# A change to a kernel

A Trainium2 kernel in Tile for eight cores. Each change is traced through the code before it is run; then its result is given, and at the end why.

## The inputs

From the reference program:

~~~python
D_MODEL = 1024
BATCH = 1
SEQ = 1024
DEPTH = 1
N_META = 16
CHUNK = 128
META_PAD = (-N_META) % CHUNK
RET_HEADS = 8
RET_DK = 64
RET_DV = 128
RET_QK_W = RET_HEADS * RET_DK
RET_V_W = RET_HEADS * RET_DV
MLA_HEADS = 8
MLA_Q_RANK = 384
MLA_KV_RANK = 256
MLA_NOPE = 64
MLA_ROPE = 32
MLA_DV = 64
MLA_QK = MLA_NOPE + MLA_ROPE
D_FF = ((-(-8 * D_MODEL // 3) + 255) // 256) * 256
ROPE_BASE = 10000.0
RMS_EPS = 1e-6
GN_EPS = 1e-5
SPLIT_SIZES = (RET_QK_W, RET_QK_W, RET_V_W, RET_V_W, MLA_Q_RANK, MLA_KV_RANK, MLA_ROPE, D_MODEL, D_MODEL)
SPLIT_IDX = tuple(int(s) for s in np.cumsum(SPLIT_SIZES)[:-1])
D_IN = int(sum(SPLIT_SIZES))
kernel_name = "hybrid_retention_mla_gated_encoder"
_drawn_inputs = setup_float32
def setup_float32(seed: int = 0) -> dict:
    key = jax.random.key(0)
    ks = jax.random.split(key, 24)
    f32 = jnp.float32
    def nrm(k, shape, fan_in):
        return jax.random.normal(k, shape, f32) * (fan_in ** -0.5)
    def gain(k, shape):
        return 1.0 + 0.02 * jax.random.normal(k, shape, f32)
    h_idx = jnp.arange(RET_HEADS, dtype=f32)
    gamma = 1.0 - 2.0 ** (-5.0 - h_idx)
    decay_base = jnp.log(-jnp.log(gamma))
    return {
        'x': jax.random.normal(ks[0], (BATCH, SEQ, D_MODEL), f32),
        'meta_tokens': jax.random.normal(ks[1], (N_META, D_MODEL), f32),
        'norm_mix_w': gain(ks[2], (DEPTH, D_MODEL)),
        'w_in': nrm(ks[3], (DEPTH, D_MODEL, D_IN), D_MODEL),
        'ret_decay_fwd': decay_base[None] + 0.05 * jax.random.normal(ks[4], (DEPTH, RET_HEADS), f32),
        'ret_decay_bwd': decay_base[None] + 0.05 * jax.random.normal(ks[5], (DEPTH, RET_HEADS), f32),
        'ret_gn_w': gain(ks[6], (DEPTH, RET_V_W)),
        'w_ret_out': nrm(ks[7], (DEPTH, RET_V_W, D_MODEL), RET_V_W),
        'mla_q_norm_w': gain(ks[8], (DEPTH, MLA_Q_RANK)),
        'w_uq': nrm(ks[9], (DEPTH, MLA_Q_RANK, MLA_HEADS * MLA_QK), MLA_Q_RANK),
        'mla_kv_norm_w': gain(ks[10], (DEPTH, MLA_KV_RANK)),
        'w_uk': nrm(ks[11], (DEPTH, MLA_KV_RANK, MLA_HEADS * MLA_NOPE), MLA_KV_RANK),
        'w_uv': nrm(ks[12], (DEPTH, MLA_KV_RANK, MLA_HEADS * MLA_DV), MLA_KV_RANK),
        'w_mla_out': nrm(ks[13], (DEPTH, MLA_HEADS * MLA_DV, D_MODEL), MLA_HEADS * MLA_DV),
        'w_o': nrm(ks[14], (DEPTH, D_MODEL, D_MODEL), D_MODEL),
        'norm_ffn_w': gain(ks[15], (DEPTH, D_MODEL)),
        'w_ffn_gate': nrm(ks[16], (DEPTH, D_MODEL, D_FF), D_MODEL),
        'w_ffn_up': nrm(ks[17], (DEPTH, D_MODEL, D_FF), D_MODEL),
        'w_ffn_down': nrm(ks[18], (DEPTH, D_FF, D_MODEL), D_FF),
        'norm_final_w': gain(ks[19], (D_MODEL,)),
    }
def setup_float32(seed=0):
    import zlib
    import numpy as np
    out = dict(_drawn_inputs(seed))
    spreads = {}
    factors = {'norm_mix_w': 3.718,
     'ret_gn_w': 7.971,
     'mla_q_norm_w': 8.0,
     'mla_kv_norm_w': 8.0,
     'norm_ffn_w': 12.805,
     'norm_final_w': 8.057}
    for name, (base, spread) in spreads.items():
        noise = np.random.default_rng([zlib.crc32(name.encode()), seed]).standard_normal(out[name].shape)
        drawn = base * np.exp(spread * noise) if base else spread * noise
        out[name] = __import__('jax').numpy.asarray(drawn.astype(out[name].dtype))
    for name, factor in factors.items():
        out[name] = (out[name] * factor).astype(out[name].dtype)
    return out
def setup_inputs():
    return {k: jnp.asarray(v).astype(jnp.bfloat16) for k, v in setup_float32(0).items()}
~~~

## The kernel

This version passes the check below.

~~~python
from contextlib import ExitStack
import numpy as np
import concourse.bass as bass
from concourse import mybir
F32, BF, FP16 = mybir.dt.float32, mybir.dt.bfloat16, mybir.dt.float16
AF, OP, AX = mybir.ActivationFunctionType, mybir.AluOpType, mybir.AxisListType
GROUP = [list(range(8))]
T, D, FF, NM = 1024, 1024, 2816, 16
SC = 96.0 ** -0.5
def input_shard_spec():
    m = ("core_a", "core_b", "hbm")
    return {
        "x": (None, m, None),
        "w_uq": (None, None, m),
        "w_uk": (None, None, m),
        "w_uv": (None, None, m),
        "ret_decay_fwd": (None, m),
        "ret_decay_bwd": (None, m),
        "ret_gn_w": (None, m),
    }
def rope_table(dim):
    half = dim // 2
    inv = (10000.0 ** (-np.arange(half, dtype=np.float32) / half)).astype(np.float32)
    ang = np.arange(T + NM, dtype=np.float32)[:, None] * inv[None, :]
    c, s = np.cos(ang), np.sin(ang)
    return np.stack([c, c], 1), np.stack([-s, s], 1)
def constants():
    rc, rs = rope_table(64)
    mc, ms = rope_table(32)
    ret = np.concatenate([rc[:, 0], rs.reshape(-1, 64)], 1)
    mla = np.concatenate([mc.reshape(-1, 32), ms.reshape(-1, 32)], 1)
    p = np.arange(128)
    pos, neg = np.maximum(p[None] - p[:, None], 0), np.maximum(p[:, None] - p[None], 0)
    cols = np.stack([127 - p, p, p + 1, 128 - p, np.maximum(15 - p, 0), 0 * p, 0 * p, 0 * p], 1)
    dec = np.concatenate([pos, neg, cols], 1).astype(np.float32)
    cs = (np.concatenate([mla[16:, 0:32].T, mla[16:, 32:64].T], 0) * SC).astype(np.float16)
    rot = ret[16:].reshape(8, 128, 96).transpose(1, 0, 2).reshape(128, 768).astype(np.float16)
    return ret[:16].astype(np.float16), mla.astype(np.float32), dec, cs, rot
def kernel(tc, ins, outs):
    nc = tc.nc
    E = mybir.EngineType
    with (
        tc.sbuf_pool(name="sb", bufs=1) as sb,
        tc.psum_pool(name="ps", bufs=1) as ps,
        tc.manual_schedule(engines={E.PE, E.Activation, E.DVE, E.Pool, E.SP}),
    ):
        body(tc, nc, sb, ps, ins, outs[0])
def body(tc, nc, sb, ps, ins, out):
    ret_np, mla_np, dec_np, cs_np, rot_np = constants()
    c_ret = nc.inline_tensor(ret_np, name="c_ret")
    c_mla = nc.inline_tensor(mla_np, name="c_mla")
    c_dec = nc.inline_tensor(dec_np, name="c_dec")
    c_cs = nc.inline_tensor(cs_np, name="c_cs")
    c_rot = nc.inline_tensor(rot_np, name="c_rot")
    c_id16 = nc.inline_tensor(np.eye(128, dtype=np.float16), name="c_id16")
    w_in = ins["w_in"][0].rearrange("(k p) n -> p k n", p=128)
    SYNC = mybir.DependencyInfo(mybir.DependencyClass.Sync, mybir.DependencyReason.DATA)
    flat = lambda ap: ap.rearrange("p t f -> p (t f)")
    v4 = lambda ap: ap.rearrange("p (b t) -> p b t", t=128)
    big = lambda name: ps.tile([128, 2, 512], F32, name=name, tag="big", bufs=2)
    mm = lambda name: ps.tile([128, 512], F32, name=name, tag="mm", bufs=4)
    tr = lambda name: ps.tile([128, 1024], FP16, name=name, tag="mm", bufs=4)
    half = lambda hf: slice(4 * hf, 4 * hf + 4)
    cols = lambda c: slice(512 * c, 512 * c + 512)
    opened, streams = [], []
    def exchange(shared, sems=1):
        if opened:
            opened.pop().__exit__(None, None, None)
        cm = tc.collective(replica_groups=GROUP, shared_outs=shared, sems=sems, stream=len(streams))
        streams.append(cm)
        cc = cm.__enter__()
        opened.append(cm)
        return cc
    bulk = []
    def load(dst, src):
        d = nc.sync.dma_start(out=dst, in_=src)
        if len(bulk) >= 3:
            tc.add_manual_dep(d.ins, bulk[-3].name, SYNC, reason="bounded prefetch")
        bulk.append(d.ins)
        return d
    def behind(d, trig):
        tc.add_manual_dep(d.ins, trig.ins.name, SYNC, reason="behind the exchange")
        return d
    def small(dst, src, eng):
        return eng.dma_start(out=dst, in_=src, allow_slow_non_contiguous=True)
    vec = lambda v, k: v[0].rearrange("(k p) -> p k", p=128)
    x_own = sb.tile([128, D], BF, name="x_own")
    nc.sync.dma_start(out=x_own[:], in_=ins["x"][0])
    id16 = sb.tile([128, 128], FP16, name="id16")
    nc.scalar.dma_start(out=id16[:], in_=c_id16[:, :])
    nw = sb.tile([128, 2, 8], BF, name="nw")
    small(nw[:, 0, :], vec(ins["norm_mix_w"], 8), nc.scalar)
    wh = sb.tile([128, 8, 384], BF, name="wh", tag="wh")
    wc = sb.tile([128, 8, 672], BF, name="wc", tag="W")
    for i in range(4):
        nc.sync.dma_start(out=wc[:, 2 * i:2 * i + 2, :], in_=w_in[:, 2 * i:2 * i + 2, 3072:3744])
    ucall = sb.tile([128, 8, D], FP16, name="ucall", tag="U")
    call = sb.tile([128, 8, 768], FP16, name="call", tag="C")
    oall = sb.tile([128, 8, 64], FP16, name="oall")
    yall = sb.tile([128, 8, 128], FP16, name="yall")
    cc0 = exchange([ucall[:], call[:], oall[:], yall[:]], sems=4)
    pid = nc.partition_id()
    x_meta = sb.tile([16, D], BF, name="x_meta", tag="sA")
    nc.gpsimd.dma_start(out=x_meta[:], in_=ins["meta_tokens"][:, :])
    mrot_own = sb.tile([128, 64], F32, name="mrot_own")
    small(mrot_own[:], c_mla[bass.ds(pid * 128 + 16, 128), :], nc.gpsimd)
    qkw = sb.tile([128, 6], BF, name="qkw")
    small(qkw[:, 0:3], vec(ins["mla_q_norm_w"], 3), nc.sync)
    small(qkw[:, 3:5], vec(ins["mla_kv_norm_w"], 2), nc.sync)
    small(qkw[:, 5:6], ins["ret_gn_w"][0].rearrange("(p o) -> p o", o=1), nc.sync)
    wuq = sb.tile([128, 3, 96], BF, name="wuq")
    small(wuq[:], ins["w_uq"][0].rearrange("(k p) n -> p k n", p=128), nc.sync)
    wukv = sb.tile([128, 2, 128], BF, name="wukv")
    small(wukv[:, :, 0:64], ins["w_uk"][0].rearrange("(k p) n -> p k n", p=128), nc.sync)
    small(wukv[:, :, 64:128], ins["w_uv"][0].rearrange("(k p) n -> p k n", p=128), nc.sync)
    for off, base, n in ((0, 0, 64), (64, 512, 64), (128, 1024, 128), (256, 2048, 128)):
        nc.sync.dma_start(out=wh[:, :, off:off + n], in_=w_in[:, :, bass.ds(pid * n + base, n)])
    mrotm = sb.tile([16, 64], F32, name="mrotm")
    nc.sync.dma_start(out=mrotm[:], in_=c_mla[0:16, :])
    qcs = sb.tile([128, T], FP16, name="qcs")
    nc.sync.dma_start(out=qcs[64:128, :], in_=c_cs[:, :])
    nhalf = sb.tile([128, 8], F32, name="nhalf")
    nc.vector.memset(nhalf[:], -0.5)
    ones = sb.tile([128, 128], FP16, name="ones")
    nc.vector.memset(ones[:], 1.0)
    cnat = sb.tile([128, 768], FP16, name="cnat")
    nc.vector.memset(cnat[:, 640:704], 0.0)
    nc.vector.memset(qcs[0:64, :], SC)
    av = sb.tile([128, 9, 65], FP16, name="av")
    nc.vector.memset(av[:, :, 64:65], 1.0)
    ak2 = sb.tile([97, T + NM], FP16, name="ak2")
    nc.vector.memset(ak2[96:97, :], 1.0)
    st = sb.tile([128, 8, 128], F32, name="st", tag="gd")
    nc.vector.memset(st[64:128, 0, :], 0.0)
    cmn = sb.tile([16, 384], FP16, name="cmn")
    nc.vector.memset(cmn[:, 256:320], 0.0)
    def rstd(dst, ms, eps, n=1, p=128):
        tmp = sb.tile([128, 8], F32, name="rtmp", bufs=4)
        nc.vector.tensor_scalar(tmp[:p, :n], ms, 1.0, eps, op0=OP.mult, op1=OP.add)
        return nc.gpsimd.tensor_tensor(dst, tmp[:p, :n], nhalf[:p, :n], op=OP.pow)
    junk = lambda: sb.tile([128, D], BF, name="junk", bufs=1)
    junkv = lambda: sb.tile([128, 512], BF, name="junkv", bufs=1)
    warm = lambda n: [nc.tensor.matmul(pw[:, 0:128], ones[:], ones[:], start=True, stop=True) for _ in range(n)]
    pw = mm("warm")
    warm(34)
    sso = sb.tile([128, 4], F32, name="sso")
    nc.scalar.activation(junk()[:, 0:512], x_own[:, 0:512], AF.Square, scale=1.0 / 32, accum_out=sso[:, 0:1])
    nc.vector.scalar_tensor_tensor(junkv()[:], x_own[:, 512:1024], 1.0 / D, x_own[:, 512:1024], op0=OP.mult, op1=OP.mult, accum_out=sso[:, 1:2])
    nwf = sb.tile([128, 2, 8], F32, name="nwf")
    r_own = sb.tile([128, 2], F32, name="r_own")
    rt = sb.tile([128, 1], F32, name="rt")
    nc.vector.scalar_tensor_tensor(rt[:], sso[:, 0:1], 1e-6, sso[:, 1:2], op0=OP.add, op1=OP.add)
    nc.gpsimd.tensor_tensor(r_own[:, 0:1], rt[:], nhalf[:, 0:1], op=OP.pow)
    nc.vector.tensor_copy(nwf[:, 0, :], nw[:, 0, :])
    dg = sb.tile([128, 128], FP16, name="dg", bufs=2)
    nc.vector.tensor_scalar(dg[:], id16[:], r_own[:, 0:1], None, op0=OP.mult)
    uT = sb.tile([128, 8, 128], FP16, name="uT")
    pto = [mm("pt_own0"), mm("pt_own1")]
    for k in range(8):
        nc.tensor.matmul(pto[k // 4][:, 128 * (k % 4):128 * (k % 4) + 128], x_own[:, 128 * k:128 * k + 128], dg[:], start=True, stop=True)
    nc.vector.tensor_tensor(uT[:, 4:8, :], v4(pto[1][:]), nwf[:, 0, 4:8].unsqueeze(2).to_broadcast((128, 4, 128)), op=OP.mult)
    for k in range(4):
        nc.scalar.activation(uT[:, k, :], pto[0][:, 128 * k:128 * k + 128], AF.Copy, scale=nwf[:, 0, k:k + 1])
    sel = sb.tile([128, 96], FP16, name="sel")
    nc.gpsimd.tensor_copy(sel[:], id16[:, 0:96])
    nc.gpsimd.tensor_copy(sel[96:128, 64:96], id16[96:128, 96:128])
    idn = sb.tile([128, 128], FP16, name="idn")
    nc.gpsimd.tensor_scalar(idn[:], id16[:], -1.0, None, op0=OP.mult)
    def rope(dst, src, cos, sin, shape, eng, dt=F32):
        p, n, h = shape
        a, b = (sb.tile([128, 4 if h == 32 else 1, 2, h], dt, name=f"rope_{i}{h}", bufs=3)[:p, :n] for i in "ab")
        eng.tensor_tensor(a, src, cos, op=OP.mult)
        for i in range(2):
            eng.tensor_tensor(b[:, :, i, :], src[:, :, 1 - i, :], sin[:, :, i, :], op=OP.mult)
        eng.tensor_tensor(dst, a, b, op=OP.add)
    h16 = lambda ap: ap.rearrange("p (n a h) -> p n a h", n=1, a=2)
    pcq, pck = mm("pcq"), mm("pck")
    for k in range(8):
        nc.tensor.matmul(pck[:, 0:288], uT[:, k, :], wc[:, k, 384:672], start=k == 0, stop=k == 7)
        nc.tensor.matmul(pcq[:, 0:384], uT[:, k, :], wc[:, k, 0:384], start=k == 0, stop=k == 7)
    ss = sb.tile([128, 4], F32, name="ss_c")
    rc = sb.tile([128, 4], F32, name="r_c")
    nc.scalar.activation(junk()[:, 0:256], pck[:, 0:256], AF.Square, scale=1.0 / 16, accum_out=ss[:, 1:2])
    nc.scalar.activation(junk()[:, 0:384], pcq[:, 0:384], AF.Square, scale=384.0 ** -0.5, accum_out=ss[:, 0:1])
    rope(h16(cnat[:, 704:736]), h16(pck[:, 256:288]), h16(mrot_own[:, 0:32]), h16(mrot_own[:, 32:64]), (128, 1, 16), nc.vector)
    pow_c = rstd(rc[:, 0:2], ss[:, 0:2], 1e-6, n=2)
    nc.vector.tensor_copy(cnat[:, 736:768], cnat[:, 704:736])
    qkwf = sb.tile([128, 6], F32, name="qkwf")
    nc.vector.tensor_copy(qkwf[:], qkw[:])
    nc.vector.tensor_scalar(cnat[:, 384:640], pck[:, 0:256], rc[:, 1:2], None, op0=OP.mult)
    nc.scalar.activation(cnat[:, 0:384], pcq[:, 0:384], AF.Copy, scale=rc[:, 0:1])
    wuqs = sb.tile([128, 3, 128], FP16, name="wuqs")
    wukvs = sb.tile([128, 2, 128], FP16, name="wukvs")
    nc.scalar.activation(junk()[0:16, :], x_meta[:], AF.Square, scale=1.0 / 32, accum_out=sso[0:16, 3:4])
    rstd(r_own[0:16, 1:2], sso[0:16, 3:4], 1e-6, p=16)
    pack = sb.tile([128, 768], FP16, name="pack")
    ptk, ptq = tr("pt_ck"), tr("pt_cq")
    for j in (3, 4, 5, 0, 1, 2):
        pt = ptq if j < 3 else ptk
        nc.tensor.transpose(pt[:, 128 * (j % 3):128 * (j % 3) + 128], cnat[:, 128 * j:128 * j + 128], id16[:])
    nc.vector.tensor_copy(pack[:, 384:768], ptk[:, 0:384])
    nc.vector.tensor_copy(pack[:, 0:384], ptq[:, 0:384])
    inc = cc0.remote_dma_broadcast_einops(call[:], pack[:], remote_sem=cc0.sems[0], repeat="R p f -> S p R f")
    inc0 = cc0.remote_dma_broadcast_einops(ucall[:], flat(uT[:]), remote_sem=cc0.sems[1], repeat="R p f -> S p R f")
    cc0.wait_inc(cc0.sems[0], inc, acquire=[call[:]], expected_ns=5500)
    cc0.wait_inc(cc0.sems[1], inc0, acquire=[ucall[:]], expected_ns=11000)
    for k in range(3):
        d = nc.gpsimd.tensor_scalar(wuqs[:, k, 0:96], wuq[:, k, :], qkwf[:, k:k + 1], None, op0=OP.mult)
        first_w = first_w if k else d
    nc.gpsimd.tensor_copy(wuqs[:, :, 96:112], wuqs[:, :, 80:96])
    nc.gpsimd.tensor_copy(wuqs[:, :, 112:128], wuqs[:, :, 64:80])
    for k in range(2):
        nc.gpsimd.tensor_scalar(wukvs[:, k, :], wukv[:, k, :], qkwf[:, 3 + k:4 + k], None, op0=OP.mult)
    crotm = sb.tile([16, 96], FP16, name="crotm")
    behind(nc.sync.dma_start(out=crotm[:], in_=c_ret[:, :]), first_w)
    dcy = sb.tile([128, 2], BF, name="dcy")
    for i, key in enumerate(("ret_decay_fwd", "ret_decay_bwd")):
        small(dcy[:, i:i + 1], ins[key][0:1, 0:1].to_broadcast((128, 1)), nc.sync)
    crot = sb.tile([128, 8, 96], FP16, name="crot")
    nc.sync.dma_start(out=crot[:], in_=c_rot.rearrange("p (t f) -> p t f", t=8) if hasattr(c_rot, "rearrange") else c_rot[:, :].rearrange("p (t f) -> p t f", t=8))
    cdec = sb.tile([128, 264], F32, name="cdec")
    nc.sync.dma_start(out=cdec[:], in_=c_dec[:, :])
    def ring(name, k, n, src, at=None):
        at = sb.tile([128, 4096], BF, name=name, tag="ring", bufs=9) if at is None else at
        r = at[:, :k * n].rearrange("p (k n) -> p k n", k=k)
        for h in range(2):
            load(r[:, h * k // 2:(h + 1) * k // 2], src[:, h * k // 2:(h + 1) * k // 2])
        return r
    wg = [ring(f"wg{i}", 8, 512, w_in[:, :, 3744 + 512 * i:4256 + 512 * i]) for i in range(4)]
    wro, wmo, wo = ([ring(f"{key}{i}", 4, D, ins[key][0].rearrange("(k p) n -> p k n", p=128)[:, 4 * i:4 * i + 4, :]) for i in range(n)]
                    for key, n in (("w_ret_out", 2), ("w_mla_out", 1), ("w_o", 2)))
    wf_bc = sb.tile([128, D], BF, name="wf_bc")
    load(wf_bc[:], ins["norm_final_w"].rearrange("(o d) -> o d", o=1).to_broadcast((128, D)))
    small(nw[:, 1, :], vec(ins["norm_ffn_w"], 8), nc.sync)
    FCH = [(512 * i, min(512, FF - 512 * i)) for i in range(6)]
    w_gate = ins["w_ffn_gate"][0].rearrange("(k p) n -> p k n", p=128)
    w_up = ins["w_ffn_up"][0].rearrange("(k p) n -> p k n", p=128)
    w_down = ins["w_ffn_down"][0].rearrange("(k p) n -> p k n", p=128)
    dgm = sb.tile([16, 16], FP16, name="dgm")
    nc.vector.tensor_scalar(dgm[:], id16[0:16, 0:16], r_own[0:16, 1:2], None, op0=OP.mult)
    uTm = sb.tile([128, 8, 16], FP16, name="uTm")
    pt = mm("pt_meta")
    for k in range(8):
        nc.tensor.matmul(pt[:, 16 * k:16 * k + 16], x_meta[:, 128 * k:128 * k + 128], dgm[:], start=True, stop=True)
    nc.vector.tensor_tensor(uTm[:], pt[:, 0:128].rearrange("p (k t) -> p k t", k=8), nwf[:, 0, :].unsqueeze(2).to_broadcast((128, 8, 16)), op=OP.mult)
    pcm = mm("pcm")
    for k in range(8):
        nc.tensor.matmul(pcm[0:16, 0:288], uTm[:, k, :], wc[:, k, 384:672], start=k == 0, stop=k == 7)
    prj = sb.tile([128, 9, 384], FP16, name="prj", tag="P")
    def meta_ret():
        pmm = mm("pmm")
        for k in range(8):
            nc.tensor.matmul(pmm[0:16, 0:256], uTm[:, k, :], wh[:, k, 0:256], start=k == 0, stop=k == 7)
        nc.scalar.copy(prj[0:16, 8, 0:256], pmm[0:16, 0:256])
    nc.scalar.activation(junk()[0:16, 0:256], pcm[0:16, 0:256], AF.Square, scale=1.0 / 16, accum_out=ss[0:16, 2:3])
    rstd(rc[0:16, 2:3], ss[0:16, 2:3], 1e-6, p=16)
    xTo = sb.tile([128, 2, 512], BF, name="xTo")
    def x_transposed():
        for a in range(2):
            ptx = mm("ptx")
            for b in range(4):
                k = 4 * a + b
                nc.tensor.matmul(ptx[:, 128 * b:128 * b + 128], x_own[:, 128 * k:128 * k + 128], id16[:], start=True, stop=True)
            nc.scalar.copy(xTo[:, a, :], ptx[:])
    x_transposed()
    warm(14)
    id32 = sb.tile([128, 128], F32, name="id32")
    nc.gpsimd.tensor_copy(id32[:], id16[:])
    gnh = sb.tile([128, 1], F32, name="gnh")
    nc.gpsimd.tensor_scalar(gnh[:], qkwf[:, 5:6], 0.5, None, op0=OP.mult)
    cmeta = sb.tile([128, 3, 16], FP16, name="cmeta")
    rgt = sb.tile([128, 8, 128], FP16, name="rgt", tag="rgt")
    sg = sb.tile([128, 8, 128], FP16, name="sg", tag="sg")
    qkr = sb.tile([128, 9, 128], FP16, name="qkr")
    qfb = sb.tile([128, 8, 128], FP16, name="qfb", tag="qfb")
    kfb = sb.tile([128, 9, 128], FP16, name="kfb", tag="kfb")
    ed = sb.tile([128, 3], F32, name="ed")
    dm = sb.tile([128, 128], F32, name="dm")
    mask = sb.tile([128, 128], F32, name="mask")
    wv = sb.tile([128, 8], F32, name="wv")
    wks = sb.tile([128, 8], F32, name="wks")
    r4 = lambda ap: ap.rearrange("p t (b h) -> p t b h", b=2)
    def rot(p, t0, n, c, tab, eng):
        ts, cs = slice(t0, t0 + n), slice(c, c + 64)
        rope(r4(qkr[:p, ts, cs]), r4(prj[:p, ts, cs]), tab[:, :, 0:32].unsqueeze(2).to_broadcast((p, n, 2, 32)), r4(tab[:, :, 32:96]), (p, n, 32), eng, FP16)
    def ret_proj(t):
        pm = mm("pm")
        for k in range(8):
            nc.tensor.matmul(pm[:, 0:384], ucall[:, t, 128 * k:128 * k + 128], wh[:, k, :], start=k == 0, stop=k == 7)
        nc.scalar.copy(prj[:, t, :], pm[:, 0:384])
    def decays_a():
        nc.scalar.activation(ed[:, 0:2], dcy[:], AF.Exp)
        nc.gpsimd.tensor_copy(ed[0:64, 2:3], ed[0:64, 0:1])
        nc.gpsimd.tensor_copy(ed[64:128, 2:3], ed[64:128, 1:2])
        for c, e in ((0, 0), (1, 1), (2, 0), (3, 1), (4, 0)):
            nc.gpsimd.tensor_scalar(wv[:, c:c + 1], cdec[:, 256 + c:257 + c], ed[:, e:e + 1], None, op0=OP.mult)
        nc.gpsimd.tensor_scalar(wv[:, 5:6], ed[:, 2:3], 128.0, None, op0=OP.mult)
        nc.vector.tensor_scalar(dm[:], cdec[:, 0:128], ed[:, 0:1], None, op0=OP.mult)
        nc.vector.scalar_tensor_tensor(dm[:], cdec[:, 128:256], ed[:, 1:2], dm[:], op0=OP.mult, op1=OP.add)
    def decays_b():
        nc.scalar.activation(wv[:, 0:6], wv[:, 0:6], AF.Exp, scale=-1.0)
        nc.scalar.activation(mask[:], dm[:], AF.Exp, scale=-1.0)
        nc.gpsimd.tensor_scalar(wks[:, 0:5], wv[:, 0:5], 0.125, None, op0=OP.mult)
        rot(16, 8, 1, 64, crotm[:].unsqueeze(1), nc.gpsimd)
        nc.gpsimd.tensor_scalar(kfb[0:16, 8, 0:64], qkr[0:16, 8, 64:128], wks[0:16, 4:5], None, op0=OP.mult)
    def ret_rot(hf):
        hs = half(hf)
        rot(128, 4 * hf, 4, 64, crot[:, hs], nc.vector)
        for i in range(2):
            nc.vector.tensor_scalar(kfb[:, hs, 64 * i:64 * i + 64], qkr[:, hs, 64:128], wks[:, i:i + 1], None, op0=OP.mult)
        rot(128, 4 * hf, 4, 0, crot[:, hs], nc.gpsimd)
        nc.scalar.activation(rgt[:, hs, :], prj[:, hs, 256:384], AF.Tanh, scale=0.5)
    def ret_q(hf):
        hs = half(hf)
        for i in range(2):
            nc.vector.tensor_scalar(qfb[:, hs, 64 * i:64 * i + 64], qkr[:, hs, 0:64], wv[:, 2 + i:3 + i], None, op0=OP.mult)
        nc.vector.scalar_tensor_tensor(sg[:, hs, :], rgt[:, hs, :], 1.0, prj[:, hs, 256:384], op0=OP.add, op1=OP.mult)
    keys = call[:, :, 640:768]
    aq = sb.tile([128, T], FP16, name="aq")
    aq2 = sb.tile([97, T], FP16, name="aq2")
    mx = sb.tile([128, 8], F32, name="mx")
    mxm = sb.tile([128, 8], F32, name="mxm")
    nm = sb.tile([128, 8], FP16, name="nm")
    on = sb.tile([128, 8, 64], FP16, name="on")
    pTT = []
    rs_o = sb.tile([128, 8], F32, name="rs_o")
    def meta_c():
        nc.vector.tensor_scalar(cmn[:, 0:256], pcm[0:16, 0:256], rc[0:16, 2:3], None, op0=OP.mult)
        rope(h16(cmn[:, 320:352]), h16(pcm[0:16, 256:288]), h16(mrotm[:, 0:32]), h16(mrotm[:, 32:64]), (16, 1, 16), nc.vector)
        nc.vector.tensor_copy(cmn[:, 352:384], cmn[:, 320:352])
    def meta_t():
        pt = tr("pt_cm")
        for j in range(3):
            nc.tensor.transpose(pt[:, 16 * j:16 * j + 16], cmn[:, 128 * j:128 * j + 128], id16[0:16, 0:16])
        nc.vector.tensor_copy(flat(cmeta[:]), pt[:, 0:48])
    def mla_q(hf):
        pq = mm("pq")
        for k in range(3):
            nc.tensor.matmul(pq[:], wuqs[:, k, :], call[:, half(hf), 128 * k:128 * k + 128], start=k == 0, stop=k == 2)
        nc.vector.tensor_tensor(aq[:, cols(hf)], pq[:], qcs[:, cols(hf)], op=OP.mult)
    def mla_k(hf):
        pk = mm("pk")
        for k in range(2):
            nc.tensor.matmul(pk[0:64, :], wukvs[:, k, 0:64], call[:, half(hf), 384 + 128 * k:512 + 128 * k], start=k == 0, stop=k == 1)
        (nc.vector.tensor_copy if hf else nc.scalar.copy)(keys[0:64, half(hf), :], v4(pk[0:64, :]))
    def mla_km():
        pk = mm("pk")
        for k in range(2):
            nc.tensor.matmul(pk[0:64, 0:16], wukvs[:, k, 0:64], cmeta[:, k, :], start=k == 0, stop=k == 1)
        nc.scalar.copy(cmeta[0:64, 2, :], pk[0:64, 0:16])
        pv = mm("pvm")
        for k in range(2):
            nc.tensor.matmul(pv[0:16, 0:64], cmeta[:, k, :], wukvs[:, k, 64:128], start=k == 0, stop=k == 1)
        nc.scalar.copy(av[0:16, 8, 0:64], pv[0:16, 0:64])
    def mla_mm():
        psm = mm("psm")
        for t in range(8):
            nc.tensor.matmul(psm[:, 16 * t:16 * t + 16], aq[:, 128 * t:128 * t + 128], cmeta[:, 2, :], start=True, stop=True)
        nc.vector.reduce_max(out=mxm[:], in_=psm[:, 0:128].rearrange("p (t m) -> p t m", t=8), axis=AX.X)
    def mla_ak2():
        nc.gpsimd.tensor_copy(ak2[0:96, 0:T].rearrange("p (t f) -> p t f", t=8), keys[0:96])
        nc.gpsimd.tensor_copy(ak2[0:96, T:T + NM], cmeta[0:96, 2, :])
    def mla_max(t):
        pS = big("pS")
        for j in range(2):
            nc.tensor.matmul(pS[:, j, :], aq[:, 128 * t:128 * t + 128], keys[:, 4 * j:4 * j + 4, :], start=True, stop=True)
        nc.vector.reduce_max(out=mx[:, t:t + 1], in_=pS[:], axis=AX.XY)
        if t % 4 == 3:
            nc.vector.tensor_tensor(nm[:, half(t // 4)], mx[:, half(t // 4)], mxm[:, half(t // 4)], op=OP.max)
    def mla_sel(hf):
        p2 = mm("p2")
        nc.tensor.matmul(p2[0:96, :], sel[:], aq[:, cols(hf)], start=True, stop=True)
        nc.scalar.copy(aq2[0:96, cols(hf)], p2[0:96, :])
    def mla_row(hf):
        pr = mm("pr")
        for i in range(4):
            t = 4 * hf + i
            nc.tensor.matmul(pr[96:97, 128 * i:128 * i + 128], nm[:, t:t + 1], idn[:], start=True, stop=True)
        nc.vector.tensor_copy(aq2[96:97, cols(hf)], pr[96:97, :])
    def mla_exp(hf, j):
        if j == 0:
            pTT.append(sb.tile([128, 9, 512], FP16, name=f"pT{hf}", tag="W"))
        pS = big("pST")
        for a in range(2):
            kt = 2 * j + a
            nc.tensor.matmul(pS[:, a, :], ak2[0:97, 128 * kt:128 * kt + 128], aq2[:, cols(hf)], start=True, stop=True)
        nc.scalar.activation(pTT[hf][:, 2 * j:2 * j + 2, :], pS[:], AF.Exp)
    def mla_expm(hf):
        pS = mm("pSm")
        nc.tensor.matmul(pS[0:16, :], ak2[0:97, T:T + NM], aq2[:, cols(hf)], start=True, stop=True)
        nc.scalar.activation(pTT[hf][0:16, 8, :], pS[0:16, :], AF.Exp)
    def mla_v():
        pv = mm("pv")
        pvv = pv[:].rearrange("p (t f) -> p t f", t=8)
        for t in range(8):
            for k in range(2):
                nc.tensor.matmul(pvv[:, t, :], call[:, t, 384 + 128 * k:512 + 128 * k], wukvs[:, k, 64:128], start=k == 0, stop=k == 1)
        nc.scalar.copy(av[:, 0:8, 0:64], pvv)
    def mla_pv(hf):
        hs = half(hf)
        po = mm("po")
        pov = po[:, 0:260].rearrange("p (t f) -> p t f", t=4)
        for i in range(4):
            for kt in (8, 0, 1, 2, 3, 4, 5, 6, 7):
                kp = 128 if kt < 8 else 16
                nc.tensor.matmul(pov[:, i, :], pTT[hf][:kp, kt, 128 * i:128 * i + 128], av[:kp, kt, :], start=kt == 8, stop=kt == 7)
        nc.vector.reciprocal(rs_o[:, hs], pov[:, :, 64])
        nc.vector.tensor_tensor(on[:, hs, :], pov[:, :, 0:64], rs_o[:, hs].unsqueeze(2).to_broadcast((128, 4, 64)), op=OP.mult)
    def mla_send():
        inc = cc0.remote_dma_broadcast_einops(oall[:], on[:], remote_sem=cc0.sems[2], rearrange="R p S f -> S p R f")
        cc0.wait_inc(cc0.sems[2], inc, acquire=[oall[:]], expected_ns=2500)
    stb = sb.tile([128, 8, 128], BF, name="stb", tag="sA")
    qT = sb.tile([64, 8, 128], FP16, name="rqT", tag="rqT")
    kT = sb.tile([64, 8, 128], FP16, name="rkT", tag="rkT")
    qfbT = sb.tile([128, 8, 128], FP16, name="qfbT", tag="rqfbT")
    vb = prj[:, :, 128:256]
    smk = sb.tile([128, 8, 128], BF, name="smk")
    yT = sb.tile([128, 8, 128], FP16, name="yT", tag="rkT")
    ygn = sb.tile([128, 8, 128], FP16, name="ygn", tag="rgt")
    yg = sb.tile([128, 8, 128], FP16, name="yg", tag="qfb")
    mv = sb.tile([128, 8, 2], F32, name="mv")
    rs_y = sb.tile([128, 8], F32, name="rs_y")
    nb = sb.tile([128, 8], F32, name="nb")
    pys = [None, None]
    def ret_tr(i):
        src, dst, w = ((qkr[:, 0:8, 0:64], qT, 64), (qkr[:, 0:8, 64:128], kT, 64), (qfb, qfbT, 128))[i]
        pt = tr("pt_r")
        for t in range(8):
            nc.tensor.transpose(pt[0:w, 128 * t:128 * t + 128], src[:, t, :], id16[:])
        if i == 0:
            nc.scalar.activation(flat(dst[:]), pt[0:w, :], AF.Copy, scale=0.125)
        else:
            nc.vector.tensor_copy(flat(dst[:]), pt[0:w, :])
    def ret_state():
        for a in range(2):
            pst = mm("pst")
            pv_ = v4(pst[:])
            for s in range(4 * a, 4 * a + 4):
                if s == 0:
                    nc.tensor.matmul(pv_[0:64, 0, :], kfb[0:16, 8, 0:64], prj[0:16, 8, 128:256], start=True, stop=True)
                    continue
                nc.tensor.matmul(pv_[0:64, s % 4, :], kfb[:, s - 1, 0:64], prj[:, s - 1, 128:256], start=True, stop=True)
                nc.tensor.matmul(pv_[64:128, s % 4, :], kfb[:, 8 - s, 64:128], prj[:, 8 - s, 128:256], start=True, stop=True)
            for s in range(4 * a, 4 * a + 4):
                if s == 0:
                    nc.vector.tensor_copy(st[0:64, 0, :], pv_[0:64, 0, :])
                else:
                    nc.vector.scalar_tensor_tensor(st[:, s, :], st[:, s - 1, :], wv[:, 5:6], pv_[:, s % 4, :], op0=OP.mult, op1=OP.add)
        nc.gpsimd.tensor_copy(stb[0:64], st[0:64])
        nc.scalar.copy(stb[64:128], st[64:128, ::-1, :])
    def ret_score(hf):
        psS = mm("psS")
        for i in range(4):
            t = 4 * hf + i
            nc.tensor.matmul(psS[:, 128 * i:128 * i + 128], kT[:, t, :], qT[:, t, :], start=True, stop=True)
        nc.vector.tensor_tensor(smk[:, half(hf), :], v4(psS[:]), mask[:].unsqueeze(1).to_broadcast((128, 4, 128)), op=OP.mult)
    def ret_y(hf):
        py = pys[hf] = mm("py")
        for i in range(4):
            t = 4 * hf + i
            o = py[:, 128 * i:128 * i + 128]
            nc.tensor.matmul(o, smk[:, t, :], vb[:, t, :], start=True, stop=False)
            nc.tensor.matmul(o, qfbT[:, t, :], stb[:, t, :], start=False, stop=True)
        st6 = sb.tile([128, 4, 6], F32, name="st6", bufs=2)
        for i in range(4):
            t = 4 * hf + i
            nc.vector.bn_stats(st6[:, i, :], py[:, 128 * i:128 * i + 128])
        for i in range(4):
            nc.vector.bn_aggr(mv[:, 4 * hf + i, :], st6[:, i, :])
        rstd(rs_y[:, half(hf)], mv[:, half(hf), 1], 1e-5, n=4)
    def ret_norm(hf):
        hs = half(hf)
        if hf:
            for i in range(4):
                t = 4 * hf + i
                nc.vector.tensor_scalar(ygn[:, t, :], pys[hf][:, 128 * i:128 * i + 128], mv[:, t, 0:1], rs_y[:, t:t + 1], op0=OP.subtract, op1=OP.mult)
            return
        nc.vector.scalar_tensor_tensor(nb[:, hs], mv[:, hs, 0], -1.0, rs_y[:, hs], op0=OP.mult, op1=OP.mult)
        for i in range(4):
            t = 4 * hf + i
            nc.scalar.activation(ygn[:, t, :], pys[hf][:, 128 * i:128 * i + 128], AF.Identity, scale=rs_y[:, t:t + 1], bias=nb[:, t:t + 1])
    def ret_gate(hf):
        hs = half(hf)
        nc.vector.tensor_tensor(yg[:, hs, :], ygn[:, hs, :], sg[:, hs, :], op=OP.mult)
    def ret_send():
        pt = tr("pt_y")
        for t in range(8):
            nc.tensor.transpose(pt[:, 128 * t:128 * t + 128], yg[:, t, :], id16[:])
        nc.vector.tensor_scalar(flat(yT[:]), pt[:], gnh[:], None, op0=OP.mult)
        inc = cc0.remote_dma_broadcast_einops(yall[:], yT[:], remote_sem=cc0.sems[3], rearrange="R p S f -> S p R f")
        cc0.wait_inc(cc0.sems[3], inc, acquire=[yall[:]], expected_ns=2500)
    gt = sb.tile([128, 4, 512], FP16, name="gt")
    pgs = [None] * 4
    def gates(c, part=None):
        if part in (None, 0):
            pgs[c] = mm("pg")
        for b in range(4) if part is None else (2 * part, 2 * part + 1):
            for k in range(8):
                nc.tensor.matmul(pgs[c][:, 128 * b:128 * b + 128], wg[c][:, k, 128 * b:128 * b + 128], uT[:, k, :], start=k == 0, stop=k == 7)
        if part in (None, 1):
            nc.scalar.activation(gt[:, c, :], pgs[c][:], AF.Tanh, scale=0.5)
    def proj(dst, w, src, nk, b0, n):
        for k in range(nk):
            for b in range(n):
                cs = slice(128 * (b0 + b), 128 * (b0 + b) + 128)
                nc.tensor.matmul(dst[:, 128 * b:128 * b + 128], w[k // 4][:, k % 4, cs], src[:, k, :], start=k + b == 0, stop=k + b == nk + n - 2)
    mla_q(0)
    mla_k(0)
    mla_k(1)
    meta_c()
    mla_q(1)
    mla_max(0)
    meta_t()
    mla_max(1)
    mla_v()
    mla_km()
    mla_max(2)
    mla_mm()
    mla_sel(0)
    mla_sel(1)
    mla_max(3)
    mla_ak2()
    ret_proj(0)
    mla_row(0)
    mla_max(4)
    ret_proj(1)
    mla_max(5)
    meta_ret()
    decays_a()
    decays_b()
    ret_proj(2)
    mla_max(6)
    ret_proj(3)
    mla_max(7)
    ret_proj(4)
    ret_rot(0)
    ret_q(0)
    mla_row(1)
    ret_proj(5)
    mla_exp(0, 0)
    ret_proj(6)
    mla_exp(0, 1)
    ret_proj(7)
    spare = sb.tile([128, 2, 4096], BF, name="spareU", tag="U")
    spare = [spare[:, 0, :], spare[:, 1, :], sb.tile([128, 4096], BF, name="spareC", tag="C")[:]]
    wgu, wdn = [], []
    for c, (o, n) in enumerate(FCH):
        wgu.append([ring(f"w{a}{c}", 8, n, w[:, :, o:o + n], spare.pop(0) if spare else None) for a, w in (("gate", w_gate), ("up", w_up))])
    for c in range(6):
        k = min(4, 22 - 4 * c)
        wdn.append(ring(f"wdown{c}", k, D, w_down[:, 4 * c:4 * c + k, :]))
    mla_exp(0, 2)
    ret_rot(1)
    mla_exp(0, 3)
    mla_expm(0)
    ret_tr(1)
    gates(0, 0)
    gates(0, 1)
    ret_state()
    ret_q(1)
    mla_pv(0)
    ret_tr(0)
    ret_tr(2)
    mla_exp(1, 0)
    ret_score(0)
    ret_score(1)
    mla_exp(1, 1)
    ret_y(0)
    ret_y(1)
    mla_exp(1, 2)
    mla_exp(1, 3)
    ret_norm(0)
    gates(1)
    mla_expm(1)
    ret_norm(1)
    ret_gate(0)
    ret_gate(1)
    ret_send()
    mla_pv(1)
    mla_send()
    gates(2)
    gates(3)
    oT = sb.tile([128, 4, 128], FP16, name="oT")
    mb = sb.tile([128, 8, 128], F32, name="mb", tag="gd")
    mT = sb.tile([128, 8, 128], BF, name="mT", tag="rqT")
    gtv = lambda i, b0, n: v4(flat(gt[:, 2 * i:2 * i + 2, :]))[:, b0:b0 + n, :]
    for b0, n in ((0, 4), (4, 4)):
        pyr = mm("pyr")
        proj(pyr, wro, yall, 8, b0, n)
        nc.vector.scalar_tensor_tensor(mb[:, b0:b0 + n, :], gtv(0, b0, n), 1.0, v4(pyr[:, 0:128 * n]), op0=OP.add, op1=OP.mult)
    nc.vector.tensor_copy(nwf[:, 1, :], nw[:, 1, :])
    pt = tr("pt_o")
    for k in range(4):
        nc.tensor.transpose(pt[:, 128 * k:128 * k + 128], flat(oall[:, 2 * k:2 * k + 2, :]), id16[:])
    nc.scalar.copy(flat(oT[:]), pt[:, 0:512])
    for b0, n in ((0, 4), (4, 3), (7, 1)):
        pym = mm("pym")
        proj(pym, wmo, oT, 4, b0, n)
        ma = sb.tile([128, 4, 128], F32, name="ma", tag="g1", bufs=2)[:, 0:n, :]
        nc.vector.scalar_tensor_tensor(ma, gtv(1, b0, n), 1.0, v4(pym[:, 0:128 * n]), op0=OP.add, op1=OP.mult)
        nc.vector.tensor_tensor(mT[:, b0:b0 + n, :], ma, mb[:, b0:b0 + n, :], op=OP.add)
    h2T = sb.tile([128, 8, 128], F32, name="h2T", tag="P")
    u2T = sb.tile([128, 8, 128], BF, name="u2T", tag="sA")
    sqT = sb.tile([128, 8, 128], BF, name="sqT", tag="sg")
    xTv = v4(flat(xTo[:]))
    for b0, n in ((0, 4), (4, 3), (7, 1)):
        ph = mm("ph")
        proj(ph, wo, mT, 8, b0, n)
        bs = slice(b0, b0 + n)
        nc.vector.scalar_tensor_tensor(h2T[:, bs, :], v4(ph[:, 0:128 * n]), 0.5, xTv[:, bs, :], op0=OP.mult, op1=OP.add)
        nc.vector.tensor_tensor(u2T[:, bs, :], h2T[:, bs, :], nwf[:, 1, bs].unsqueeze(2).to_broadcast((128, n, 128)), op=OP.mult)
        nc.scalar.activation(sqT[:, bs, :], h2T[:, bs, :], AF.Square)
    sq = sb.tile([128, 6], F32, name="sq")
    r2 = sb.tile([128, 2], F32, name="r2")
    r2b = sb.tile([128, 128], FP16, name="r2b")
    aT = sb.tile([128, 22, 128], BF, name="aT", tag="W")
    def ffn_half(c, a):
        n = FCH[c][1]
        pg = mm("pgu")
        for k in range(8):
            for b in range(n // 128):
                nc.tensor.matmul(pg[:, 128 * b:128 * b + 128], wgu[c][a][:, k, 128 * b:128 * b + 128], u2T[:, k, :], start=k + b == 0, stop=k + b == 6 + n // 128)
        return pg
    def factor_a():
        pss = big("pss")[:, 0, :]
        for b in range(8):
            nc.tensor.matmul(pss[:, 0:1], sqT[:, b, :], ones[:, 0:1], start=b == 0, stop=b == 7)
        nc.vector.tensor_scalar(sq[:, 5:6], pss[:, 0:1], 1.0 / D, None, op0=OP.mult)
        rstd(r2[:, 0:1], sq[:, 5:6], 1e-6)
        dg2 = sb.tile([128, 128], FP16, name="dg", bufs=2)
        nc.vector.tensor_scalar(dg2[:], id16[:], r2[:, 0:1], None, op0=OP.mult)
        return dg2
    def factor_b(dg2):
        prb = big("prb")[:, 0, :]
        nc.tensor.matmul(prb[:, 0:128], ones[:], dg2[:], start=True, stop=True)
        nc.vector.tensor_copy(r2b[:], prb[:, 0:128])
    h2 = sb.tile([128, D], F32, name="h2", tag="wh")
    def h2_natural():
        ptn = big("ptn")
        for b in range(8):
            nc.tensor.transpose(ptn[:, b // 4, 128 * (b % 4):128 * (b % 4) + 128], h2T[:, b, :], id32[:])
        nc.scalar.copy(h2[:].rearrange("p (a f) -> p a f", a=2), ptn[:])
    for c, (o, n) in enumerate(FCH):
        nb_ = n // 128
        pg = ffn_half(c, 0)
        if c == 0:
            dg2 = factor_a()
            h2_natural()
        pu = ffn_half(c, 1)
        if c == 0:
            factor_b(dg2)
            yfin = sb.tile([128, 8, D], BF, name="yfin", tag="U")
            rall = sb.tile([128, 8, 1], F32, name="rall")
            cc4 = exchange([yfin[:], rall[:]], sems=5)
        rb = r2b[:].unsqueeze(1).to_broadcast((128, nb_, 128))
        g1 = sb.tile([128, 512], F32, name="g1", bufs=2)
        nc.vector.tensor_tensor(v4(g1[:, 0:n]), v4(pg[:, 0:n]), rb, op=OP.mult)
        sl = sb.tile([128, 512], BF, name="sl", bufs=2)
        nc.scalar.activation(sl[:, 0:n], g1[:, 0:n], AF.Silu)
        sr = sb.tile([128, 512], BF, name="sr", bufs=2)
        nc.vector.tensor_tensor(v4(sr[:, 0:n]), v4(sl[:, 0:n]), rb, op=OP.mult)
        nc.vector.tensor_tensor(flat(aT[:, 4 * c:4 * c + nb_, :]), pu[:, 0:n], sr[:, 0:n], op=OP.mult)
    yo = sb.tile([128, D], BF, name="yo", tag="rqfbT")
    h3 = sb.tile([128, D], F32, name="h3", tag="gd")
    KQ = 8
    pd = [big("pd"), big("pd")]
    PIECES = ((0, 384, pd[0][:, 0, 0:384]), (384, 256, pd[1][:, 0, 0:256]), (640, 256, pd[0][:, 1, 0:256]), (896, 128, pd[1][:, 1, 0:128]))
    for k in range(KQ):
        for o, n, pq in PIECES:
            nc.tensor.matmul(pq, aT[:, k, :], wdn[k // 4][:, k % 4, o:o + n], start=k == 0, stop=False)
    for q, (o, n, pq) in enumerate(PIECES):
        cs = slice(o, o + n)
        for k in range(KQ, 22):
            nc.tensor.matmul(pq, aT[:, k, :], wdn[k // 4][:, k % 4, cs], start=False, stop=k == 21)
        nc.vector.tensor_tensor(h3[:, cs], pq, h2[:, cs], op=OP.add)
        nc.vector.tensor_tensor(yo[:, cs], h3[:, cs], wf_bc[:, cs], op=OP.mult)
        nc.scalar.activation(junk()[:, 0:n], h3[:, cs], AF.Square, scale=1.0 / 32, accum_out=sq[:, q:q + 1])
        if q == 2:
            nc.vector.reduce_sum(out=sq[:, 4:5], in_=sq[:, 0:3], axis=AX.X)
        inc = cc4.remote_dma_broadcast_einops(yfin[:, :, cs], yo[:, cs], remote_sem=cc4.sems[q], repeat="R p f -> S p R f")
    nc.vector.scalar_tensor_tensor(sq[:, 5:6], sq[:, 3:4], 1e-6, sq[:, 4:5], op0=OP.add, op1=OP.add)
    nc.gpsimd.tensor_tensor(r2[:, 1:2], sq[:, 5:6], nhalf[:, 0:1], op=OP.pow)
    inc2 = cc4.remote_dma_broadcast_einops(rall[:], r2[:, 1:2], remote_sem=cc4.sems[4], repeat="R p f -> S p R f")
    for q, (o, n, pq) in enumerate(PIECES):
        cc4.wait_inc(cc4.sems[q], inc, acquire=[yfin[:, :, o:o + n]], expected_ns=3000)
    cc4.wait_inc(cc4.sems[4], inc2, acquire=[rall[:]], expected_ns=2000)
    opened.pop().__exit__(None, None, None)
    out_t = out[0].rearrange("(r p) d -> p r d", p=128)
    for r in (0, 1, 2, 4, 5, 3, 6, 7):
        if r in (3, 6):
            nc.scalar.activation(yfin[:, r, :], yfin[:, r, :], AF.Copy, scale=rall[:, r, 0:1])
        else:
            nc.vector.tensor_scalar(yfin[:, r, :], yfin[:, r, :], rall[:, r, 0:1], None, op0=OP.mult)
    for lo, hi in ((0, 1), (1, 3), (3, 6), (6, 8)):
        nc.sync.dma_start(out=out_t[:, lo:hi, :], in_=yfin[:, lo:hi, :])
~~~

## The check

Each version is built for the chip and then run in the instruction-level simulator with its race detector on. The run must end, and the outputs must be finite and agree with the reference within bounds. A version can fail by a data race, a semaphore race, a deadlock, NaN or inf, wrong values, a read of memory that it has not written, or a refusal by the build. The simulator fills memory that was never written with NaN and refuses most reads of bytes that still belong to an earlier tile. Tile gives a tile its slot at its first write; tiles of one tag take their slots in the order in which the code first writes them, while other ready work may be reordered; a deadlock over slots is found when the kernel is built.

## Change 1, to the kernel above

~~~diff
--- before.py
+++ after.py
@@ -204,13 +204,14 @@
     inc0 = cc0.remote_dma_broadcast_einops(ucall[:], flat(uT[:]), remote_sem=cc0.sems[1], repeat="R p f -> S p R f")
     cc0.wait_inc(cc0.sems[0], inc, acquire=[call[:]], expected_ns=5500)
     cc0.wait_inc(cc0.sems[1], inc0, acquire=[ucall[:]], expected_ns=11000)
+    id32 = sb.tile([128, 128], F32, name="id32")
+    first_w = nc.gpsimd.tensor_copy(id32[:], id16[:])
     for k in range(3):
-        d = nc.gpsimd.tensor_scalar(wuqs[:, k, 0:96], wuq[:, k, :], qkwf[:, k:k + 1], None, op0=OP.mult)
-        first_w = first_w if k else d
-    nc.gpsimd.tensor_copy(wuqs[:, :, 96:112], wuqs[:, :, 80:96])
-    nc.gpsimd.tensor_copy(wuqs[:, :, 112:128], wuqs[:, :, 64:80])
+        nc.vector.tensor_scalar(wuqs[:, k, 0:96], wuq[:, k, :], qkwf[:, k:k + 1], None, op0=OP.mult)
+    nc.vector.tensor_copy(wuqs[:, :, 96:112], wuqs[:, :, 80:96])
+    nc.vector.tensor_copy(wuqs[:, :, 112:128], wuqs[:, :, 64:80])
     for k in range(2):
-        nc.gpsimd.tensor_scalar(wukvs[:, k, :], wukv[:, k, :], qkwf[:, 3 + k:4 + k], None, op0=OP.mult)
+        nc.vector.tensor_scalar(wukvs[:, k, :], wukv[:, k, :], qkwf[:, 3 + k:4 + k], None, op0=OP.mult)
     crotm = sb.tile([16, 96], FP16, name="crotm")
     behind(nc.sync.dma_start(out=crotm[:], in_=c_ret[:, :]), first_w)
     dcy = sb.tile([128, 2], BF, name="dcy")
@@ -252,8 +253,6 @@
         for k in range(8):
             nc.tensor.matmul(pmm[0:16, 0:256], uTm[:, k, :], wh[:, k, 0:256], start=k == 0, stop=k == 7)
         nc.scalar.copy(prj[0:16, 8, 0:256], pmm[0:16, 0:256])
-    nc.scalar.activation(junk()[0:16, 0:256], pcm[0:16, 0:256], AF.Square, scale=1.0 / 16, accum_out=ss[0:16, 2:3])
-    rstd(rc[0:16, 2:3], ss[0:16, 2:3], 1e-6, p=16)
     xTo = sb.tile([128, 2, 512], BF, name="xTo")
     def x_transposed():
         for a in range(2):
@@ -262,10 +261,8 @@
                 k = 4 * a + b
                 nc.tensor.matmul(ptx[:, 128 * b:128 * b + 128], x_own[:, 128 * k:128 * k + 128], id16[:], start=True, stop=True)
             nc.scalar.copy(xTo[:, a, :], ptx[:])
-    x_transposed()
-    warm(14)
-    id32 = sb.tile([128, 128], F32, name="id32")
-    nc.gpsimd.tensor_copy(id32[:], id16[:])
+    nc.scalar.activation(junk()[0:16, 0:256], pcm[0:16, 0:256], AF.Square, scale=1.0 / 16, accum_out=ss[0:16, 2:3])
+    rstd(rc[0:16, 2:3], ss[0:16, 2:3], 1e-6, p=16)
     gnh = sb.tile([128, 1], F32, name="gnh")
     nc.gpsimd.tensor_scalar(gnh[:], qkwf[:, 5:6], 0.5, None, op0=OP.mult)
     cmeta = sb.tile([128, 3, 16], FP16, name="cmeta")
@@ -314,6 +311,8 @@
         hs = half(hf)
         for i in range(2):
             nc.vector.tensor_scalar(qfb[:, hs, 64 * i:64 * i + 64], qkr[:, hs, 0:64], wv[:, 2 + i:3 + i], None, op0=OP.mult)
+    def ret_sg(hf):
+        hs = half(hf)
         nc.vector.scalar_tensor_tensor(sg[:, hs, :], rgt[:, hs, :], 1.0, prj[:, hs, 256:384], op0=OP.add, op1=OP.mult)
     keys = call[:, :, 640:768]
     aq = sb.tile([128, T], FP16, name="aq")
@@ -504,10 +503,13 @@
             for b in range(n):
                 cs = slice(128 * (b0 + b), 128 * (b0 + b) + 128)
                 nc.tensor.matmul(dst[:, 128 * b:128 * b + 128], w[k // 4][:, k % 4, cs], src[:, k, :], start=k + b == 0, stop=k + b == nk + n - 2)
+    meta_c()
+    meta_ret()
+    x_transposed()
+    warm(4)
     mla_q(0)
     mla_k(0)
     mla_k(1)
-    meta_c()
     mla_q(1)
     mla_max(0)
     meta_t()
@@ -525,7 +527,6 @@
     mla_max(4)
     ret_proj(1)
     mla_max(5)
-    meta_ret()
     decays_a()
     decays_b()
     ret_proj(2)
@@ -555,14 +556,14 @@
     mla_expm(0)
     ret_tr(1)
     gates(0, 0)
+    ret_tr(0)
+    ret_q(1)
     gates(0, 1)
     ret_state()
-    ret_q(1)
     mla_pv(0)
-    ret_tr(0)
     ret_tr(2)
+    ret_score(0)
     mla_exp(1, 0)
-    ret_score(0)
     ret_score(1)
     mla_exp(1, 1)
     ret_y(0)
@@ -573,12 +574,14 @@
     gates(1)
     mla_expm(1)
     ret_norm(1)
+    ret_sg(0)
+    ret_sg(1)
     ret_gate(0)
     ret_gate(1)
+    gates(2)
     ret_send()
     mla_pv(1)
     mla_send()
-    gates(2)
     gates(3)
     oT = sb.tile([128, 4, 128], FP16, name="oT")
     mb = sb.tile([128, 8, 128], F32, name="mb", tag="gd")
@@ -587,13 +590,14 @@
     for b0, n in ((0, 4), (4, 4)):
         pyr = mm("pyr")
         proj(pyr, wro, yall, 8, b0, n)
+        if b0 == 0:
+            pt = tr("pt_o")
+            for k in range(4):
+                nc.tensor.transpose(pt[:, 128 * k:128 * k + 128], flat(oall[:, 2 * k:2 * k + 2, :]), id16[:])
+            nc.scalar.copy(flat(oT[:]), pt[:, 0:512])
         nc.vector.scalar_tensor_tensor(mb[:, b0:b0 + n, :], gtv(0, b0, n), 1.0, v4(pyr[:, 0:128 * n]), op0=OP.add, op1=OP.mult)
     nc.vector.tensor_copy(nwf[:, 1, :], nw[:, 1, :])
-    pt = tr("pt_o")
-    for k in range(4):
-        nc.tensor.transpose(pt[:, 128 * k:128 * k + 128], flat(oall[:, 2 * k:2 * k + 2, :]), id16[:])
-    nc.scalar.copy(flat(oT[:]), pt[:, 0:512])
-    for b0, n in ((0, 4), (4, 3), (7, 1)):
+    for b0, n in ((0, 2), (2, 3), (5, 3)):
         pym = mm("pym")
         proj(pym, wmo, oT, 4, b0, n)
         ma = sb.tile([128, 4, 128], F32, name="ma", tag="g1", bufs=2)[:, 0:n, :]
@@ -662,7 +666,7 @@
         nc.vector.tensor_tensor(flat(aT[:, 4 * c:4 * c + nb_, :]), pu[:, 0:n], sr[:, 0:n], op=OP.mult)
     yo = sb.tile([128, D], BF, name="yo", tag="rqfbT")
     h3 = sb.tile([128, D], F32, name="h3", tag="gd")
-    KQ = 8
+    KQ = 4
     pd = [big("pd"), big("pd")]
     PIECES = ((0, 384, pd[0][:, 0, 0:384]), (384, 256, pd[1][:, 0, 0:256]), (640, 256, pd[0][:, 1, 0:256]), (896, 128, pd[1][:, 1, 0:128]))
     for k in range(KQ):
@@ -686,10 +690,14 @@
     cc4.wait_inc(cc4.sems[4], inc2, acquire=[rall[:]], expected_ns=2000)
     opened.pop().__exit__(None, None, None)
     out_t = out[0].rearrange("(r p) d -> p r d", p=128)
-    for r in (0, 1, 2, 4, 5, 3, 6, 7):
+    nc.vector.tensor_scalar(yfin[:, 0, 0:512], yfin[:, 0, 0:512], rall[:, 0, 0:1], None, op0=OP.mult)
+    nc.vector.tensor_scalar(yfin[:, 0, 512:1024], yfin[:, 0, 512:1024], rall[:, 0, 0:1], None, op0=OP.mult)
+    for r in (1, 2, 4, 5, 3, 6, 7):
         if r in (3, 6):
             nc.scalar.activation(yfin[:, r, :], yfin[:, r, :], AF.Copy, scale=rall[:, r, 0:1])
         else:
             nc.vector.tensor_scalar(yfin[:, r, :], yfin[:, r, :], rall[:, r, 0:1], None, op0=OP.mult)
-    for lo, hi in ((0, 1), (1, 3), (3, 6), (6, 8)):
+    nc.sync.dma_start(out=out_t[:, 0, 0:512], in_=yfin[:, 0, 0:512])
+    nc.sync.dma_start(out=out_t[:, 0, 512:1024], in_=yfin[:, 0, 512:1024])
+    for lo, hi in ((1, 3), (3, 6), (6, 8)):
         nc.sync.dma_start(out=out_t[:, lo:hi, :], in_=yfin[:, lo:hi, :])
~~~

### Trace

1. Hunks in the diff's order.
 - Hunk 1: `id32` is allocated and written earlier (GpSimd, [128,128] F32) and becomes `first_w`. The `wuqs` and `wukvs` scaling moves from GpSimd to VectorE.
 - Hunks 2 and 3: the meta `AF.Square` and its `rstd` go below the definition of `x_transposed`. The inline `x_transposed()`, `warm(14)` and the old `id32` are removed.
 - Hunk 4: `ret_q` is cut in two. The `sg` line, which reads `rgt` and `prj`, becomes `ret_sg`.
 - Hunk 5: `meta_c()`, `meta_ret()`, `x_transposed()`, `warm(4)` now precede `mla_q(0)`. The later `meta_ret()` goes (hunk 6).
 - Hunk 7: `ret_tr(0)`, `ret_q(1)` and `ret_score(0)` move up.
 - Hunk 8: `ret_sg(0)`, `ret_sg(1)` come after `ret_norm(1)`. `gates(2)` precedes `ret_send()`.
 - Hunk 9: the `pt_o` transposes move between the two `pyr` halves. The `pym` split becomes 2, 3, 3.
 - Hunk 10: `KQ` 8 to 4.
 - Hunk 11: the row-0 scaling and store are cut into two 512-column halves.

2. Hunk 1 operands. `wuq` is BF, `qkwf` is an F32 [128,1] pointer scalar, and `wuqs` is FP16, all in SBUF. The Trainium skill's VectorE page lets a scalar operand be read per partition at its own dtype. `nc.vector.tensor_copy(qkwf[:], qkw[:])` stands earlier on VectorE. The copies `80:96` to `96:112` and `64:80` to `112:128` read columns written by the three preceding instructions, and Tile tracks that read-after-write. `id16` is loaded at the start, so `id32` has a written source, and `h2_natural` reads the same object `id32`. The DMA of `crotm` waits on a GpSimd copy that depends on neither that DMA nor anything behind it. Legal.

3. Hunks 2, 3 and 5, "mm" slots. `pw` holds one of four slots from `warm(34)` until the last `warm`. Can the new order starve? At `meta_c`, `pw` and `pcm` are live and `pt_meta` ends with the `uTm` write. `meta_ret` takes `pmm` and releases it at the ScalarE copy. The two `ptx` tiles are released by ScalarE copies. At most `pw`, `pcm`, `pmm` and one `ptx` are live, and the second `ptx` waits for a slot freed by `meta_c` or by a ScalarE copy, neither of which lies behind it. `warm(4)` then ends `pw`. This closes.

4. `meta_c` on VectorE reads `rc[0:16, 2:3]`. Its chain is `pcm` (PE), then Square on ScalarE, `rtmp` on VectorE, and pow on GpSimd. All four are issued before `meta_c` on their own engines. `cmn[:, 256:320]` is zeroed at the start. `meta_ret` reads `wh[:, k, 0:256]`, whose four DMAs precede the bounded loads on the SP queue, and writes `prj[0:16, 8, 0:256]`, the first write of tag "P". No cycle here.

5. Hunk 4 and hunk 8, who touches what. The tags are:
 - `rgt = sb.tile([128, 8, 128], FP16, name="rgt", tag="rgt")`
 - `ygn = sb.tile([128, 8, 128], FP16, name="ygn", tag="rgt")`
 - the pool is `sbuf_pool(name="sb", bufs=1)`, and neither tile gives its own `bufs`.
 So tag "rgt" has one slot. `rgt` is written by `ret_rot(0)` and `ret_rot(1)` on ScalarE. Its only readers are the two `sg` instructions. `ygn` gets the slot at its first write, which is in `ret_norm`.

6. Question: are all reads of `rgt` ahead of the first write of `ygn`? Before the change, `ret_q(0)` and `ret_q(1)` contained the `sg` line, and both came long before `ret_norm(0)`. After it, the order of calls is `ret_norm(0)`, `gates(1)`, `mla_expm(1)`, `ret_norm(1)`, `ret_sg(0)`, `ret_sg(1)`, `ret_gate(0)`, `ret_gate(1)`.
 - `ret_norm(0)`: VectorE writes `nb` (no slot needed). Then ScalarE `nc.scalar.activation(ygn[:, t, :], ...)` for t = 0..3 needs the slot of `rgt`.
 - `ret_norm(1)`: VectorE `nc.vector.tensor_scalar(ygn[:, t, :], ...)` for t = 4..7 needs the same tile `ygn`.
 - `ret_sg(0)`: VectorE reads `rgt[:, 0:4, :]`. `ret_sg(1)` reads `rgt[:, 4:8, :]`.
 A tile's release depends on all its accessors, so `rgt` is released only after `ret_sg(1)`.

7. Could VectorE run `ret_sg` first? The body is under `tc.manual_schedule(engines={E.PE, E.Activation, E.DVE, E.Pool, E.SP})`, which names VectorE's queue among those whose order is the written one, and VectorE's queue is strict FIFO by the skill. So `ret_sg(0)` stands behind the four `ygn` writes of `ret_norm(1)`. Those wait for `ygn` to own the slot; the slot waits for `rgt`'s release; that release waits for `ret_sg(1)` behind them. The cycle is closed: `ret_norm(1)` on VectorE to `ret_sg(1)` on VectorE and back through the slot. ScalarE's `ret_norm(0)` waits on the same release. Only a scheduler free to hoist `ret_sg` past `ret_norm(1)` would escape, and the manual order speaks against that.

8. Would this instead be a stale read of `rgt`? That would need `ygn` to be given the slot while `rgt` still has a pending reader. The slot is given only after release, so the cycle is met before any wrong byte is read.

9. Other shared tags. `yg` on tag "qfb" first writes in `ret_gate(0)`, after `ret_tr(2)`, the last reader of `qfb`. `yT` on "rkT" follows `ret_score(1)`, the last reader of `kT`. `sqT` on "sg" is after `ret_gate(1)`. These are in order.

10. Hunk 7: `ret_tr(0)` reads `qkr[:, 0:8, 0:64]`, both halves written by `rot(..., 0, ...)` on GpSimd in `ret_rot(0)` and `ret_rot(1)`. `ret_tr(2)` comes after `ret_q(1)`, which writes the second half of `qfb`. `ret_score(0)` has both `qT` and `kT`. Fine.

11. Hunk 9: splits (0,2), (2,3), (5,3) cover 8 blocks. The widest is 3 × 128 = 384 columns, within `ma`'s four blocks and one bank. `start=k + b == 0` fires on the first matmul only; `stop` on k = 3, b = n − 1. `pt_o` holds a second "mm" slot beside `pyr` and is released by the `oT` copy.

12. Hunk 10: k = 0..3 has `start` at k = 0, then k = 4..21 with `stop` at 21; all 22 are covered, each piece in its own bank. Hunk 11: columns 0:512 and 512:1024 of row 0 are scaled then stored, and rows 1..7 are covered by (1,3), (3,6), (6,8).

13. Weighing: one fault is found, certain under written order. The single slot of tag "rgt" is asked for by `ygn` on VectorE ahead of the last readers of `rgt` on the same queue. A build that finds slot cycles should stop there. The remaining doubt is whether the builder could reorder VectorE's work. The forecast is a deadlock over a slot.

Verdict before the run: it deadlocks (chance of passing: 6 in 100).

### Result

The version deadlocked.

~~~text
concourse.bass_interp.DeadlockException: Deadlock detected!
Tile ygn_396 (needed by I-959, InstActivation from kernel.py::480) is waiting for a slot of tag 'rgt' of pool 'sb' (bufs=1); all of that tag's slots are held by rgt_373.
Tile pg_1008 (needed by I-1009, InstMatmult from kernel.py::498) is waiting for a slot of tag 'mm' of pool 'ps' (bufs=4); all of that tag's slots are held by pSm_997, pg_963, py_908, py_929.
Tile wup2_690 (needed by I-691, InstDMACopy from kernel.py::76) is waiting for a slot of tag 'ring' of pool 'sb' (bufs=9); all of that tag's slots are held by w_mla_out0_329, w_o0_332, w_o1_335, w_ret_out0_323, w_ret_out1_326, wg2_317, wg3_320, wgate2_687, wup1_684.
If the tiles on a line above must be live at the same time, raise bufs= for their tag or give some of them another tag.
Core 0, ins I-692, InstDMACopy from kernel.py::76 deadlocked waiting for instruction I-691, InstDMACopy from kernel.py::76 to start in instruction I-692
Core 0, ins I-694, InstDMACopy from kernel.py::76 deadlocked waiting for instruction I-691, InstDMACopy from kernel.py::76 to start in instruction I-694
Core 0, ins I-698, InstDMACopy from kernel.py::76 deadlocked waiting for instruction I-697, InstDMACopy from kernels/tile_own_54d4c00350f
~~~

## Trying a fix

Step 7 found it: `ygn_396`, wanted by I-959, waits for the one 'rgt' slot, held by `rgt_373`, whose last readers come later. The 'mm' and 'ring' lines follow from it. Both `ret_sg` calls must precede `ret_norm(0)`; a separate tag would cost space. The message is cut at its end.

~~~diff
--- before.py
+++ after.py
@@ -571,10 +571,10 @@
     mla_exp(1, 2)
     mla_exp(1, 3)
+    ret_sg(0)
+    ret_sg(1)
     ret_norm(0)
     gates(1)
     mla_expm(1)
     ret_norm(1)
-    ret_sg(0)
-    ret_sg(1)
     ret_gate(0)
     ret_gate(1)
~~~

Both `sg` reads now stand before every `ygn` write, and their inputs `rgt` and `prj` are ready long before, so the slot can pass on. ScalarE then drains `pg`, `pSm` and the first `py`, which frees 'mm' slots for `gates(2)`, and that call frees `wg2` for `wup2`. No tile is added, so space is unchanged. What remains is a fault in another moved call that the deadlock hid; steps 9 to 12 hold against that. Chance of passing: 88 in 100.

The patched version passed the check.

The run passes, so the 'mm' and 'ring' waits ended with the slot cycle; the patched version was not run on a chip. The patch cures the fault for the check and gives up the deferral of the `sg` work past `ret_norm(1)`. "must precede `ret_norm(0)`" is too strong: its `ygn` writes are on ScalarE, so the calls between `ret_norm(0)` and `ret_norm(1)` would also break step 7's VectorE cycle. No run tested that place.

## Why change 1 failed

A single slot passes to the next tile only when the previous tile's last accessor is done, so no such accessor may stand behind the next tile's write on an in-order queue, or wait for work that does. The shared `tag="rgt"`, the pool's `bufs=1` and the DVE entry of `tc.manual_schedule` set this. Before the change, `ret_q` held the `sg` line, and both calls of it preceded `ret_norm(0)`.

On a chip. The build stops while the instructions are being ordered, so no program exists and nothing reaches a chip.

The trace in hindsight. The forecast was right, and by the real cause. Steps 5 to 7 decided it and hold. Step 13's open doubt, whether the builder could reorder VectorE's work, is settled: `ret_sg` was not hoisted. The trace did not foresee the secondary `mm` and `ring` waits. It named no second fault, and the patched version passes with the other edits kept.

To carry over. When a read of a tile is moved later in a manually scheduled kernel, look for the later tile that takes its slot. Check that the moved read still precedes every write to that tile on the reader's own queue, and that the read waits for nothing that stands behind such a write on another queue.
